# A change to a kernel

A Trainium2 kernel in raw Bass. Each change is traced through the code before it is run; then its result is given, and at the end why.

## The inputs

From the reference program:

~~~python
D_MODEL = 1024
BATCH = 1
SEQ = 512
DEPTH = 4
CHUNK = 64
N_MIXERS = 3
EPS = 1e-6
N_FOX = (DEPTH + 2) // 3
N_S5 = (DEPTH + 1) // 3
N_POOL = DEPTH // 3
FOX_HEADS = 16
FOX_HEAD_DIM = D_MODEL // FOX_HEADS
Q_BLOCK = 128
FOX_IN = 3 * D_MODEL + FOX_HEADS
FORGET_BIAS_CENTER = 3.0
S5_GROUP = 16
S5_GROUPS = D_MODEL // S5_GROUP
S5_STATE = 64
S5_DT_MIN = 1e-3
S5_DT_MAX = 1e-1
POOL_WINDOWS = (2, 4, 8, 16)
POOL_GROUPS = len(POOL_WINDOWS)
POOL_WIDTH = D_MODEL // POOL_GROUPS
D_FF = -(-8 * D_MODEL // (3 * 256)) * 256
F32 = jnp.float32
DEPTH_2 = 2
MLA_HEADS = 8
QK_NOPE_DIM = 64
QK_ROPE_DIM = 32
V_HEAD_DIM = 64
Q_LORA_RANK = 256
KV_LORA_RANK = 128
QK_HEAD_DIM = QK_NOPE_DIM + QK_ROPE_DIM
D_ATTN = MLA_HEADS * V_HEAD_DIM
ROPE_THETA = 10000.0
SSD_HEADS = 8
SSD_HEAD_DIM = 64
SSD_GROUPS = 2
SSD_STATE = 128
CONV_WIDTH = 4
CHUNK_2 = 128
D_SSD = SSD_HEADS * SSD_HEAD_DIM
D_CONV = D_SSD + 2 * SSD_GROUPS * SSD_STATE
D_MIX = D_ATTN + D_SSD
N_MOD = 6
def setup_inputs(seed=0):
    out = dict(first_inputs(seed))
    for name, value in second_inputs(seed + 1).items():
        if name != "x":
            out[name + "_2"] = value
    return out
def setup_inputs(seed=0):
    import zlib
    import numpy as np
    out = dict(_drawn_inputs(seed))
    spreads = {}
    factors = {'s5_a_re': 8.0,
     'pool_b': 8.0,
     'norm2_w_2': 2.722,
     'b_ada_2': 3.353,
     'q_a_norm_w_2': 8.0,
     'kv_a_norm_w_2': 8.0,
     'q_nope_norm_w_2': 8.0,
     'q_pe_norm_w_2': 8.0,
     'k_nope_norm_w_2': 8.0,
     'k_pe_norm_w_2': 8.0,
     'conv_b_2': 8.0,
     'd_skip_2': 3.04,
     'ssd_norm_w_2': 3.938}
    for name, (base, spread) in spreads.items():
        noise = np.random.default_rng([zlib.crc32(name.encode()), seed]).standard_normal(out[name].shape)
        drawn = base * np.exp(spread * noise) if base else spread * noise
        out[name] = __import__('jax').numpy.asarray(drawn.astype(out[name].dtype))
    for name, factor in factors.items():
        out[name] = (out[name] * factor).astype(out[name].dtype)
    return out
~~~

## The kernel

This version passes the check below. Parts that the changes do not touch are left out, as marked.

~~~python
from contextlib import ExitStack, contextmanager
import numpy as np
import concourse.bass as bass
from concourse import mybir
F32 = mybir.dt.float32
F32R = mybir.dt.float32r
BF16 = mybir.dt.bfloat16
I32 = mybir.dt.int32
ALU = mybir.AluOpType
ACT = mybir.ActivationFunctionType
AX = mybir.AxisListType
P = 128
S = 512
ST = S // P
D = 1024
DK = D // P
FF = 2816
FK = FF // P
EPS = 1e-6
FH = 16
G5, N5, C5 = 64, 64, 16
WINDOWS = (2, 4, 8, 16)
MH = 8
NOPE, ROPE = 64, 32
QH = NOPE + ROPE
# ... lines 26 to 30 left out
BIG = -1e30
SLOT = DK * 512
FH_K = FK // 2
# ... lines 34 to 39 left out
        self.sem = sem
        self.done = 0
    def at(self, n):
        return n + self.done
SEMAPHORES = """
    diag_ready rms_spread ada_in ada_summed ada_done
    w_hi_ready prod_done hi_ready
    h_ready turned sp_y sp_u sp_e sp_ln c_ready v_taken exp_ready pt_ready o_taken max_ready p_turned pv_done
    cm_ready q_staged k_staged ck_done logits_ready logits_taken quad_taken diff_ready pooled pads_clear
    biased s5_rows s5_step s5_loaded s5_act bin_ready cin_ready bt_ready bu_taken x_ready ct_ready5 y_taken
    b_turned c_turned bu_ready y_ready angles second_loaded sines conv_ready acs_ready
    cb_ready acsT_ready xdtd_ready bt_ready2 st_ready am_ready decay_ready xdt_ready l_ready sc_ready
# ... lines 52 to 58 stand in the diff
    return not isinstance(n, int) or n > 0
class Chain:
    def __init__(self, sem):
        self.sem, self.base, self.k = sem, 0, 0
    def __call__(self, eng, ins):
        self.k += 1
        ins.then_inc(self.sem, 1)
        eng.wait_ge(self.sem, self.base + self.k)
    @contextmanager
    def loop(self, eng, n, per):
# ... lines 69 to 75 left out
    at, n = {}, 0
    for name, rows in (("mix", 32), ("ffn", 32), ("final", 8), ("s5_d", 8), ("pool_b", 8), ("pool_s", 8)):
        at[name] = n
# ... lines 79 to 81 left out
        at[name] = n
        n += rows
    for name, rows in (("q_a", 4), ("kv_a", 2), ("conv_b", 16), ("ssd_n", 8), ("conv_w", 64), ("c", 8)):
        at[name] = n
# ... lines 86 to 88 left out
def shape_constants():
    ident = np.eye(P)
    rot = np.zeros((P, P))
    for i in range(ROPE // 2):
        rot[NOPE + ROPE // 2 + i, NOPE + i] = -1
        rot[NOPE + i, NOPE + ROPE // 2 + i] = 1
    last = np.zeros((P, P))
    last[P - 1] = 1
    future = np.where(np.arange(P)[None, :] > np.arange(P)[:, None], BIG, 0)
    half = (np.arange(P)[:, None] // N5 == (np.arange(P)[None, :] % 32) // C5).astype(float)
    rc = np.stack([1 / np.minimum(np.arange(16) + 1, w) for w in WINDOWS]).reshape(1, 64) * np.ones((P, 1))
    inv = (1.0 / (np.float32(10000.0) ** (np.arange(0, ROPE, 2, dtype=np.float32) / np.float32(ROPE)))).astype(np.float32)
    invc = np.zeros((P, 1))
    invc[NOPE:QH, 0] = np.tile(inv, 2)
# ... lines 103 to 109 stand in the diff
        n += v.shape[1]
    return at, np.concatenate(list(parts.values()), axis=1).astype(np.float32)
CONST_AT, CONSTS = shape_constants()
SPREAD = np.zeros((32, 2 * MH, QH), np.float32)
for _n in range(2 * MH):
    SPREAD[2 * _n, _n, :NOPE] = 1
    SPREAD[2 * _n + 1, _n, NOPE:] = 1
SPREAD = SPREAD.reshape(32, -1)
class Machine:
    def __init__(self, nc, ctx, d):
        self.nc, self.d, self.ctx = nc, d, ctx
        def sb(name, shape, dt=F32):
            return ctx.enter_context(nc.sbuf_tensor(name, shape, dt))
        base = nc.sbuf_base
        base = ((base() if callable(base) else base) + 31) // 32 * 32
        sb("arena", [P, (2 * DK + FK) * S + 4 * HALF_SLOT])
        def at(name, floats, shape, dt=F32):
            return nc.alloc_sbuf_tensor_at(name, shape, dt, offset=base + 4 * floats)
        self.h = at("hT", 0, [P, DK, S])
        self.act = at("act", DK * S, [P, FK, S])
        self.misc = at("misc", (DK + FK) * S, [P, 18 * S])
        self.h_hi = at("h_hi", 0, [P, DK, S], F32R)
        self.h_lo = at("h_lo", DK * S, [P, DK, S], F32R)
        self.a_hi = at("a_hi", 2 * DK * S, [P, FH_K, S], F32R)
        self.a_lo = at("a_lo", (2 * DK + FH_K) * S, [P, FH_K, S], F32R)
# ... lines 135 to 141 stand in the diff
        self.std = sb("std", [P, S])
        self.rstd = sb("rstd", [P, S])
        self.consts = sb("consts", [P, CONSTS.shape[1]])
        self.cols = sb("cols", [P, 384])
        self.mean_w = sb("mean_w", [P, P])
        self.ones = sb("ones", [P, P])
        self.identb = sb("identb", [P, P], BF16)
        self.futureb = sb("futureb", [P, P], BF16)
        self.pastb = sb("pastb", [P, P], BF16)
        self.eps = sb("eps", [P, 1])
# ... lines 152 to 161 left out
        self.gather = self.c("gather")
        self.spread = sb("spread", [32, 16 * QH])
        self.rowmask = sb("rowmask", [P, 4])
        self.ones16 = sb("ones16", [FH, S])
        self.small = sb("small", [P, 512])
        self.wf = sb("wf", [P, 2, DK, FH])
        self.mod = sb("mod", [P, 2, 48])
        self.tok_v = self.act[:, 0:8, :].rearrange("p a s -> p (a s)").rearrange("p (t d) -> p t d", t=ST)
        self.tok_out = self.act[:, 8:16, :].rearrange("p a s -> p (a s)").rearrange("p (t d) -> p t d", t=ST)
        self.ps = ctx.enter_context(nc.psum_tensor("ps", [P, 8, S], F32))
        self.w_in = [ctx.enter_context(nc.semaphore(f"w_in{i}")) for i in range(2)]
        self.chunk_done = ctx.enter_context(nc.semaphore("chunk_done"))
        self.counts = {name: Count(ctx.enter_context(nc.semaphore(name))) for name in SEMAPHORES}
        self.sem = {name: c.sem for name, c in self.counts.items()}
        self.dve = Chain(ctx.enter_context(nc.semaphore("dve_chain")))
        self.acts = Chain(ctx.enter_context(nc.semaphore("act_chain")))
        self.pool = Chain(ctx.enter_context(nc.semaphore("pool_chain")))
    def c(self, name):
        a, b = CONST_AT[name]
        return self.consts[:, a:b]
# ... lines 182 to 185 left out
    def at(self, name, n):
        return n + self.counts[name].done
    def loads(self, todo):
        def run(sp):
# ... lines 190 to 199 left out
    def load_one(self, sp, load, c0, j, slot, wait):
        aps = load(j, self.w[slot])
        if wait:
            sp.wait_ge(self.chunk_done, j + (c0 - 1))
        for dst, src in aps:
            sp.dma_start(dst, src).then_inc(self.w_in[slot], 32 // len(aps))
def finish(m, **totals):
    for name, n in totals.items():
        m.count(name).done += n
class Stage:
# ... lines 210 to 215 left out
    def vector(self, e): pass
    def scalar(self, e): pass
    def gpsimd(self, e): pass
    def end(self): pass
    def landed(self, pe, j, parity):
        if isinstance(j, int):
            pe.wait_ge(self.m.w_in[parity], 32 * ((self.c0 + j) // 2 + 1))
        else:
            i, u = j
            pe.wait_ge(self.m.w_in[parity], i * 32 + 32 * ((self.c0 + u) // 2 + 1))
# ... lines 226 to 241 left out
def val(j):
    return j if isinstance(j, int) else j[0] * 2 + j[1]
def par(j):
    return (j if isinstance(j, int) else j[1]) % 2
# ... lines 246 to 251 left out
            e.wait_ge(m.sem["sq_ready"], m.at("sq_ready", k + 1))
# ... lines 253 to 255 left out
            last.then_inc(m.sem["sq_used"], 1)
# ... lines 257 to 264 left out
                e.wait_ge(m.sem["sq_used"], m.at("sq_used", k - 1))
            nc.scalar.activation(m.sq[:, k % 2, :], m.x[:, k, :], ACT.Square).then_inc(m.sem["sq_ready"], 1)
        e.wait_ge(m.sem["sq_used"], m.at("sq_used", DK))
        nc.scalar.activation(m.rms[:], m.ps[:, 7, 0:ST], ACT.Sqrt, bias=m.eps[:, 0:1]).then_inc(m.sem["std_ready"], 1)
    def vector(self, e):
        m, nc = self.m, self.m.nc
        e.wait_ge(m.sem["std_ready"], m.at("std_ready", 1))
        m.dve(e, nc.vector.reciprocal(m.rms[:], m.rms[:]))
        for t in range(ST):
            nc.vector.tensor_scalar(m.diag[:, t, :], m.c("ident"), m.rms[:, t:t + 1], None, ALU.mult).then_inc(m.sem["diag_ready"], 1)
        e.wait_ge(m.sem["rms_spread"], m.at("rms_spread", 1))
    def end(self):
        finish(self.m, sq_ready=DK, sq_used=DK, std_ready=1, diag_ready=ST, rms_spread=1)
# ... lines 278 to 285 left out
                e.wait_ge(m.sem["h_scaled"], m.at("h_scaled", k + 1))
# ... lines 287 to 289 left out
    def vector(self, e):
        m, nc = self.m, self.m.nc
        self.stats.vector(e)
        out = m.sem["h_scaled" if self.shift else "h_ready"]
        for k in range(DK):
            nc.vector.scalar_tensor_tensor(self.dst(k), m.x[:, k, :], self.gain(k), m.ps[:, 6, :], ALU.mult, ALU.mult).then_inc(out, 1)
    def dst(self, k):
        return self.m.h[:, k, :]
    def end(self):
        self.stats.end()
        finish(self.m, h_ready=DK)
        if self.shift:
            finish(self.m, h_scaled=DK)
class GateUp(Stage):
# ... lines 304 to 308 left out
        self.src = w.rearrange("(k p) n -> p k n", p=P)
# ... lines 310 to 312 left out
    def tensor(self, e):
        m, nc = self.m, self.m.nc
        h_ready, taken = m.count("h_ready"), m.count("pair_taken")
# ... lines 316 to 330 left out
    def scalar(self, e):
        m, nc = self.m, self.m.nc
        taken, half = m.count("pair_taken"), m.count("half_ready")
# ... lines 334 to 342 left out
    def vector(self, e):
        m, nc = self.m, self.m.nc
        taken, half = m.count("pair_taken"), m.count("half_ready")
# ... lines 346 to 357 left out
    def end(self):
        if self.norm:
            self.norm.end()
        finish(self.m, pair_taken=self.n, half_ready=self.n)
class Project(Stage):
    def __init__(self, m, w, src, gate=None, turn=None, tok=None):
        super().__init__(m)
        self.tok = tok if tok is not None else m.tok_out
        self.srcs, self.gate, self.turn = src, gate, turn
# ... lines 367 to 372 left out
    def tensor(self, e):
        m, nc = self.m, self.m.nc
        taken = m.count("out_taken")
        if self.turn:
            for k in range(self.turn):
# ... lines 378 to 380 left out
                    last = nc.tensor.transpose(m.ps[:, 4 + k % 4, t * P:(t + 1) * P], self.tok[:, t, k * P:(k + 1) * P], m.c("ident"))
                last.then_inc(m.sem["turned"], 1)
        def chunk(j):
            slot = (self.c0 + par(j)) % 2
            self.landed(e, j, slot)
            if not (isinstance(j, int) and j < 2):
                e.wait_ge(taken.sem, val(j) + (taken.done - 1))
# ... lines 388 to 393 left out
            last.then_inc(m.chunk_done, 1)
        pairs(e, self.n, 2, chunk)
    def vector(self, e):
        m, nc = self.m, self.m.nc
        taken = m.count("out_taken")
        for k in range(self.turn or 0):
            e.wait_ge(m.sem["turned"], m.at("turned", k + 1))
            nc.vector.tensor_copy(m.h[:, k, :], m.ps[:, 4 + k % 4, :]).then_inc(m.sem["h_ready"], 1)
        def chunk(j):
            e.wait_ge(m.chunk_done, val(j) + (self.c0 + 1))
# ... lines 404 to 407 left out
            last.then_inc(taken.sem, 1)
        for j in range(self.n):
            chunk(j)
    def end(self):
        finish(self.m, out_taken=self.n, h_ready=self.turn or 0, turned=self.turn or 0)
class Softplus:
    def __init__(self, m, y, a, b, out):
        self.m, self.y, self.a, self.b, self.out = m, y, a, b, out
    def scalar(self, e):
# ... lines 417 to 419 left out
        nc.scalar.activation(self.a, self.a, ACT.Exp, scale=-1.0).then_inc(m.sem["sp_e"], 1)
# ... lines 421 to 434 left out
    def end(self):
        finish(self.m, sp_y=1, sp_e=1, sp_u=1, sp_ln=1)
class FoxV(Stage):
# ... lines 438 to 446 left out
    def tensor(self, e):
        m, nc = self.m, self.m.nc
        self.norm.tensor(e)
        for j in range(2):
            slot = (self.c0 + j) % 2
# ... lines 452 to 454 left out
                e.wait_ge(m.sem["sp_y"], m.at("sp_y", 1))
            for k in range(DK):
                if j == 0:
                    e.wait_ge(m.sem["h_ready"], m.at("h_ready", k + 1))
                for t in range(ST):
                    last = nc.tensor.matmul(m.ps[:, 4 * j + t, :], m.h[:, k, t * P:(t + 1) * P], v[:, k, :], start=k == 0, stop=k == DK - 1)
# ... lines 461 to 471 stand in the diff
        for j in range(2):
            e.wait_ge(m.chunk_done, self.c0 + j + 1)
# ... lines 474 to 479 stand in the diff
        e.wait_ge(m.chunk_done, self.c0 + 1)
        nc.vector.tensor_scalar(self.sp.y, m.ps[0:FH, 4, :], m.small[0:FH, self.l:self.l + 1], -1.0, ALU.add, ALU.mult).then_inc(m.sem["sp_y"], 1)
# ... lines 482 to 493 stand in the diff
        if j >= lag:
            return p, j - lag
        return (p - 1 if isinstance(p, int) else (p[0], p[1] - 1)), j - lag + self.per
    def s(self, p, j):
        return val(p) * self.per + j
    def setup_views(self):
        m = self.m
        v = m.misc
        self.lg = [v[:, i * S:(i + 1) * S] for i in (8, 9)]
        self.pb = [v[:, i * S:(i + 1) * S] for i in (10, 11)]
        self.pt = [v[:, i * S:(i + 1) * S] for i in (12, 13)]
        self.nm = m.small[:, 100:104]
        self.rs = m.small[:, 104:108]
        self.ri = m.small[:, 108:110]
    def logits(self, e, p, j):
        m, nc, s, t = self.m, self.m.nc, self.s(p, j), j % ST
        if due(s - 1):
            e.wait_ge(m.sem[self.taken], m.at(self.taken, s - 1))
        q, k = self.q(p, j), self.k(p, j)
        nc.tensor.matmul(m.ps[:, 4 + j % 2, 0:(t + 1) * P], q[:, t * P:(t + 1) * P], k[:, 0:(t + 1) * P], start=True, stop=False)
        nc.tensor.matmul(m.ps[:, 4 + j % 2, t * P:(t + 1) * P], m.identb[:], m.futureb[:], start=False, stop=True).then_inc(m.sem["logits_ready"], 1)
    def turn(self, e, p, j):
        m, nc, s, t = self.m, self.m.nc, self.s(p, j), j % ST
        e.wait_ge(m.sem["exp_ready"], m.at("exp_ready", s + 1))
        if due(s):
            e.wait_ge(m.sem["pt_ready"], m.at("pt_ready", s))
        for b in range(t + 1):
            last = nc.tensor.transpose(m.ps[:, 6, b * P:(b + 1) * P], self.pb[j % 2][:, b * P:(b + 1) * P], m.c("ident"))
        last.then_inc(m.sem["p_turned"], 1)
    def times_v(self, e, p, j):
        m, nc, s, t = self.m, self.m.nc, self.s(p, j), j % ST
        e.wait_ge(m.sem["pt_ready"], m.at("pt_ready", s + 1))
        if due(s):
            e.wait_ge(m.sem["o_taken"], m.at("o_taken", s))
# ... lines 528 to 530 left out
        last.then_inc(m.sem["pv_done"], 1)
    def exp(self, e, p, j):
        m, nc, s, t = self.m, self.m.nc, self.s(p, j), j % ST
        n = (t + 1) * P
        e.wait_ge(m.sem["max_ready"], m.at("max_ready", s + 1))
        if due(s - 1):
            e.wait_ge(m.sem["p_turned"], m.at("p_turned", s - 1))
        last = nc.scalar.activation(self.pb[j % 2][:, 0:n], self.logit_src(j)[:, 0:n], ACT.Exp, bias=self.nm[:, j % 4:j % 4 + 1],
                                    scale=self.scale, accum_out=self.rs[:, j % 4:j % 4 + 1])
        last.then_inc(m.sem["exp_ready"], 1)
    def copy_turned(self, e, p, j):
        m, nc, s, t = self.m, self.m.nc, self.s(p, j), j % ST
        e.wait_ge(m.sem["p_turned"], m.at("p_turned", s + 1))
        if due(s - 1):
            e.wait_ge(m.sem["pv_done"], m.at("pv_done", s - 1))
        nc.scalar.activation(self.pt[j % 2][:, 0:(t + 1) * P], m.ps[:, 6, 0:(t + 1) * P], ACT.Copy).then_inc(m.sem["pt_ready"], 1)
    def output(self, e, p, j):
        m, nc, s, t = self.m, self.m.nc, self.s(p, j), j % ST
        e.wait_ge(m.sem["pv_done"], m.at("pv_done", s + 1))
        m.dve(e, nc.vector.reciprocal(self.ri[:, j % 2:j % 2 + 1], self.rs[:, j % 4:j % 4 + 1]))
        nc.vector.tensor_scalar(self.out(p, j), m.ps[:, 7, (j % 2) * 64:(j % 2) * 64 + 64], self.ri[:, j % 2:j % 2 + 1], None, ALU.mult).then_inc(m.sem["o_taken"], 1)
    def run(self, e, chain, per, now, later, prologue):
# ... lines 553 to 569 left out
                    unit((i, 1 + u))
        for p in range(1 + 2 * n2, self.units):
            unit(p)
        for j in range(max(lag for lag, _ in later)):
            for lag, piece in later:
                if j < lag:
                    piece(e, *self.prev(self.units, j, lag))
# ... lines 577 to 698 stand in the diff
        self.norm, self.dst = norm, dst
        self.n = w.shape[1] // 512
        self.wv = w.rearrange("(k p) n -> p k n", p=P)
    def load(self, j, slot):
        return [(slot[:, 0:DK * 512].rearrange("p (k n) -> p k n", k=DK), self.wv[:, :, bass.ds(j * 512, 512)])]
    def tensor(self, e):
        m, nc = self.m, self.m.nc
        self.norm.tensor(e)
        for j in range(self.n):
            slot = (self.c0 + j) % 2
# ... lines 709 to 717 left out
            last.then_inc(m.chunk_done, 1)
# ... lines 719 to 721 left out
    def copies(self, e):
        m, nc = self.m, self.m.nc
        for j in range(self.n):
            e.wait_ge(m.chunk_done, self.c0 + j + 1)
            nc.scalar.activation(self.dst(j), m.ps[:, 4 * (j % 2):4 * (j % 2) + 4, :], ACT.Copy).then_inc(m.sem["quad_taken"], 1)
    def vector(self, e):
        self.norm.vector(e)
    def end(self):
        self.norm.end()
        finish(self.m, quad_taken=self.n)
class PoolMix(Stage):
# ... lines 733 to 738 left out
    def gpsimd(self, e):
        m = self.m
        m.nc.gpsimd.memset(m.misc[:, 0:4 * 544], 0.0).then_inc(m.sem["pads_clear"], 1)
    def tensor(self, e):
# ... lines 743 to 754 left out
        last.then_inc(m.chunk_done, 1)
    def scalar(self, e):
        m, nc = self.m, self.m.nc
        self.norm.scalar(e)
        for o in range(DK):
            if o < DK - 1:
                e.wait_ge(m.sem["pooled"], m.at("pooled", o + 1))
            else:
                e.wait_ge(m.chunk_done, self.c0 + 1)
            nc.scalar.activation(m.act[:, 8 + o, :], m.ps[:, o, :], ACT.Identity, bias=m.col("pool_b", o)).then_inc(m.sem["biased"], 1)
    def vector(self, e):
# ... lines 766 to 768 left out
        e.wait_ge(m.sem["pads_clear"], m.at("pads_clear", 1))
        bufs = [m.misc[:, i * 1088:(i + 1) * 1088].rearrange("p (a n) -> p a n", a=2) for i in range(2)]
        for g, w in enumerate(WINDOWS):
# ... lines 772 to 781 left out
            m.dve(e, nc.vector.tensor_tensor(dst[:, :, 0:16], a[:, :, 16:32], m.c("rc")[:, 16 * g:16 * g + 16].rearrange("p (a n) -> p a n", a=1).broadcast_to([P, 2, 16]), ALU.mult))
            nc.vector.scalar_tensor_tensor(dst[:, :, 16:512], a[:, :, 32:528], 1.0 / w, hg[:, :, 16:512], ALU.mult, ALU.subtract)
            nc.vector.tensor_tensor(dst[:, :, 0:16], dst[:, :, 0:16], hg[:, :, 0:16], ALU.subtract).then_inc(m.sem["diff_ready"], 1)
# ... lines 785 to 789 left out
    def end(self):
        self.norm.end()
        finish(self.m, pads_clear=1, diff_ready=4, pooled=DK - 1, biased=DK)
# ... lines 793 to 800 left out
    def vector(self, e): pass
    def end(self):
        finish(self.m, h_ready=DK)
def s5_buffers(m):
    v = {}
    at = 0
# ... lines 807 to 813 left out
class S5Prepare(Stage):
# ... lines 815 to 826 left out
    def tensor(self, e):
# ... lines 828 to 830 left out
        src = (b["a0"][0:32, 0:128], b["a0"][0:32, 128:256], b["a1"][0:32, 0:128])
        for i in range(3):
            last = nc.tensor.transpose(m.ps[:, 5, 32 * i:32 * i + 32], src[i], m.c("ident")[0:32, 0:32])
        last.then_inc(m.sem["turned"], 1)
# ... lines 835 to 858 left out
        e.wait_ge(m.sem["turned"], m.at("turned", 1))
# ... lines 860 to 866 left out
        for part in TURN_PARTS:
# ... lines 868 to 913 left out
    def end(self):
        finish(self.m, s5_loaded=16 * 7, s5_rows=1, turned=1, s5_step=2, s5_act=2)
# ... lines 916 to 928 left out
    def vector(self, e):
        self.prepare.rows(e)
        self.norm.vector(e)
        self.prepare.vector(e)
    def end(self):
        super().end()
        self.prepare.end()
class S5Scan(Stage):
# ... lines 937 to 945 left out
                last = nc.tensor.transpose(m.ps[:, 6, i * P:(i + 1) * P], self.tin()[i], m.c("ident"))
# ... lines 947 to 950 left out
                last = nc.tensor.transpose(m.ps[:, 7, i * P:(i + 1) * P], self.tin()[2 + i], m.c("ident"))
# ... lines 952 to 1022 left out
    def vector(self, e):
# ... lines 1024 to 1027 left out
        half = m.c("half").rearrange("p (r g c) -> p r g c", r=4, g=2)
# ... lines 1029 to 1031 left out
        def prep_b(q):
            for i, k in enumerate(("bbr", "bbi")):
                src = b[k].rearrange("p (i g c) -> p i g c", i=32, g=1)[:, bass.ds(q * 4, 4), :, :].broadcast_to([P, 4, 2, C5])
# ... lines 1035 to 1037 left out
            for i, k in enumerate(("btr", "bti")):
                src = m.ps[:, 6, i * P:(i + 1) * P].rearrange("p (a n) -> p a n", a=1).broadcast_to([P, 4, P])
                last = tt(b[k].rearrange("p (r n) -> p r n", r=4), rowm, src, ALU.mult)
            last.then_inc(m.sem["bt_ready"], 1)
        def prep_c(q):
            for i, k in enumerate(("cr", "ci")):
                src = b[k].rearrange("p (q a n) -> p q a n", q=8, a=1)[:, bass.ds(q, 1), :, :].rearrange("p q a n -> p (q a) n").broadcast_to([P, 2, N5])
# ... lines 1045 to 1048 left out
            stt(ct[1], m.ps[:, 7, P:2 * P], -1.0, m.c("half"), ALU.mult, ALU.mult).then_inc(m.sem["ct_ready5"], 1)
# ... lines 1050 to 1091 left out
    def end(self):
        n = 4 * DK
        finish(self.m, bin_ready=DK, cin_ready=DK, b_turned=DK, c_turned=DK, bt_ready=DK, ct_ready5=DK, bu_ready=n, bu_taken=n,
               x_ready=n, y_ready=n, y_taken=DK)
# ... lines 1096 to 1125 left out
    def vector(self, e):
        m, nc = self.m, self.m.nc
        e.wait_ge(m.sem["ada_done"], m.at("ada_done", self.n))
        flat = m.mod[:, :, :].rearrange("p l n -> p (l n)")[:, self.first:self.first + self.n]
        b = COL["b_ada"] + self.first
        m.dve(e, nc.vector.tensor_tensor(flat, m.ps[:, 4, 0:self.n], m.cols[:, b:b + self.n], ALU.add))
    def end(self):
        finish(self.m, ada_in=16 * self.n, ada_summed=self.n, ada_done=self.n)
class SecondSetup(Stage):
    def sync(self, e):
        m, d = self.m, self.m.d
        ld = m.count("second_loaded")
        with m.nc.allow_non_contiguous_dma(reason="short parameter vectors"):
# ... lines 1139 to 1146 left out
            for h in range(2):
                src = d["d_skip_2"].rearrange("l (t h) -> h (l t)", h=2)[h:h + 1, :].broadcast_to([64, 8])
# ... lines 1149 to 1166 left out
        for part in TURN_PARTS:
# ... lines 1168 to 1180 left out
    def end(self):
        finish(self.m, second_loaded=16 * 17, angles=1, sines=2)
# ... lines 1183 to 1191 left out
        self.tiles = [[(0, P), (P, P), (2 * P, P), (D_ZI - QH, QH)]] + [[(b * P, P) for b in range(4)]] * 3
# ... lines 1193 to 1196 left out
    def gpsimd(self, e):
        m = self.m
        m.nc.gpsimd.memset(self.pad[:, :, 0:3], 0.0).then_inc(m.sem["pads_clear"], 1)
# ... lines 1200 to 1229 left out
        e.wait_ge(m.sem["pads_clear"], m.at("pads_clear", 1))
# ... lines 1231 to 1255 left out
    def end(self):
        self.norm.end()
        self.sp.end()
        finish(self.m, quad_taken=4, conv_ready=8, pads_clear=1)
# ... lines 1260 to 1282 left out
        ident = m.c("ident")
        tr, mm = nc.tensor.transpose, nc.tensor.matmul
        ps = m.ps
# ... lines 1286 to 1300 left out
        for i, src in enumerate((self.dt, self.acs)):
# ... lines 1302 to 1306 left out
        mm(ps[:, 1, 0:32], m.c("last"), self.acsT, start=True, stop=True).then_inc(m.sem["last_spread"], 1)
# ... lines 1308 to 1416 left out
            ts(self.am[h % 2], self.acs, m.c("ident")[0:MH, h:h + 1], None, ALU.mult).then_inc(m.sem["am_ready"], 1)
# ... lines 1418 to 1456 left out
    def end(self):
        finish(self.m, cb_done=2, bt_done=2, xt_done=ST, acs_ready=1, cb_ready=2, rows_turned=1, acsT_ready=1, last_spread=1,
               xdtd_ready=ST - 1, bt_ready2=2, st_ready=ST - 1, st_done=ST - 1, am_ready=MH, decay_ready=1, xdt_ready=ST, l_ready=MH,
               bc_ready=MH, bm_ready=MH, sc_ready=MH, cth_ready=MH, y_gated=4, yh_done=MH, ysq_ready=4, ysq_used=4,
               a_ready=1, cd_ready=1, dec_arg=1, e_ready=MH, ystd_ready=2)
class LatentUp(Stage):
# ... lines 1463 to 1470 left out
        self.tok_v = mi[:, 4 * S:8 * S].rearrange("p (t n) -> p t n", t=ST)
        self.rs = [m.std, m.rstd]
        self.tmp = [mi[0:QH, 8 * S:9 * S], mi[0:QH, 9 * S:10 * S]]
        self.stat = mi[0:32, 10 * S:11 * S]
# ... lines 1475 to 1481 left out
        mm, ps = nc.tensor.matmul, m.ps
# ... lines 1483 to 1485 left out
        slot = self.c0 % 2
# ... lines 1487 to 1521 left out
            mm(ps[0:QH, 2 + n % 2, :], m.spread[:, n * QH:(n + 1) * QH], self.stat, start=True, stop=True).then_inc(m.sem["stat_spread"], 1)
# ... lines 1523 to 1564 left out
    def gpsimd(self, e):
        m, nc = self.m, self.m.nc
        for h in range(MH):
            nc.gpsimd.tensor_copy(self.item(MH + h)[NOPE:QH], self.kpe).then_inc(m.sem["kpe_copied"], 1)
        for n in range(self.ITEMS):
            e.wait_ge(m.sem["rot_done"], m.at("rot_done", n + 1))
            nc.gpsimd.tensor_tensor(self.item(n), self.item(n), m.rope[0:QH, 0, :], ALU.mult).then_inc(m.sem["cos_done"], 1)
# ... lines 1572 to 1595 left out
    def end(self):
        n = self.ITEMS
        finish(self.m, lsq_ready=3, lsq_used=3, raw_taken=n, raw_ready=n, lat_ready=3, lv_taken=ST, lv_done=ST - 1, stat_ready=1, normed=n,
               stat_spread=n, isq_ready=n, isq_used=n, rot_taken=n, rot_done=n, lstd_ready=2, kpe_copied=MH, stat_std=1, cos_done=n)
class LatentAttention(Attention):
    units = MH
    per = ST
    scale = 1.0
# ... lines 1604 to 1610 left out
    def q(self, p, j):
        return self.qs[par(p)]
    def k(self, p, j):
        return self.m.act[0:QH, bass.ds(val(p) + 12, 1), :].rearrange("p a s -> p (a s)")
    def v(self, p, j, b):
        return self.up.tok_v[:, b, bass.ds(val(p) * 64, 64)]
    def out(self, p, j):
        return self.tok[:, j, bass.ds(val(p) * 64, 64)]
    def tensor(self, e):
        m = self.m
        def now(p, j):
            if j == 0:
                e.wait_ge(m.sem["q_staged"], m.at("q_staged", val(p) + 1))
            self.logits(e, p, j)
        self.run(e, None, 0, now, [(1, self.turn), (2, self.times_v)], lambda: None)
    def logit_src(self, j):
        return self.m.ps[:, 4 + j % 2, :]
    def stage(self, e, p):
        m, nc = self.m, self.m.nc
        src = m.act[0:QH, bass.ds(val(p) + 4, 1), :].rearrange("p a s -> p (a s)")
        nc.scalar.activation(self.qs[par(p)], src, ACT.Copy, scale=QH ** -0.5).then_inc(m.sem["q_staged"], 1)
    def scalar(self, e):
        def now(p, j):
            self.exp(e, p, j)
            if j == 2 and not (isinstance(p, int) and p == self.units - 1):
                self.stage(e, p + 1 if isinstance(p, int) else (p[0], p[1] + 1))
        self.run(e, None, 0, now, [(1, self.copy_turned)], lambda: self.stage(e, 0))
    def vector(self, e):
        m, nc = self.m, self.m.nc
        def now(p, j):
            s, n = self.s(p, j), (j + 1) * P
            e.wait_ge(m.sem["logits_ready"], m.at("logits_ready", s + 1))
            nc.vector.tensor_reduce(self.nm[:, j % 4:j % 4 + 1], m.ps[:, 4 + j % 2, 0:n], AX.X, ALU.max, negate=True).then_inc(m.sem["max_ready"], 1)
        self.run(e, m.dve, self.per, now, [(2, self.output)], lambda: None)
    def end(self):
        self.finish_steps()
        finish(self.m, q_staged=self.units)
# ... lines 1648 to 1675 left out
    def end(self):
        self.stats.end()
        finish(self.m, h_ready=DK, h_scaled=DK, hi_ready=DK)
class Split(Stage):
# ... lines 1680 to 1693 left out
    def ahead(self, e, j, engine):
# ... lines 1695 to 1703 left out
        nxt = (j + 1 if isinstance(j, int) else (j[0], j[1] + 1)) if own else 0
# ... lines 1705 to 1723 left out
    def end(self):
        finish(self.m, prod_done=self.n, w_hi_ready=self.n - self.off() + (1 if self.after else 0))
# ... lines 1726 to 1759 left out
    def gpsimd(self, e):
        if self.ada:
            self.ada.gpsimd(e)
# ... lines 1763 to 1792 left out
    def end(self):
        super().end()
        if self.ada:
            self.ada.end()
        if self.norm:
            self.norm.end()
        finish(self.m, pair_taken=self.n, half_ready=self.n)
# ... lines 1800 to 1829 left out
    def end(self):
        super().end()
        finish(self.m, out_taken=self.n)
class Setup(Stage):
# ... lines 1834 to 1867 left out
    def gpsimd(self, e):
        m, nc = self.m, self.m.nc
        r = m.count("filled")
        nc.gpsimd.memset(m.act[:, 8, 0:384], 0.0).then_inc(r.sem, 1)
        for n, (buf, value) in enumerate(((m.mean_w, 1.0 / D), (m.ones, 1.0), (m.eps, EPS), (m.ones16, 1.0))):
            e.wait_ge(r.sem, n + 1)
            nc.gpsimd.memset(buf[:], value).then_inc(r.sem, 1)
    def tensor(self, e):
        m, nc = self.m, self.m.nc
        moved, taken = m.count("turned"), m.count("turn_taken")
# ... lines 1878 to 1894 left out
    def vector(self, e):
        m, nc = self.m, self.m.nc
        moved, taken = m.count("turned"), m.count("turn_taken")
# ... lines 1898 to 1902 left out
        for k in range(DK):
            e.wait_ge(moved.sem, moved.at(k + 1))
            nc.vector.tensor_copy(m.x[:, k, :], m.ps[:, k % 4, :]).then_inc(taken.sem, 1)
        e.wait_ge(moved.sem, moved.at(DK + 1))
        nc.vector.tensor_copy(m.cols[:], m.ps[:, 4, 0:384]).then_inc(taken.sem, 1)
    def end(self):
        finish(self.m, turned=DK + 1, turn_taken=DK + 1, x_loaded=16, params_loaded=16 * 21, filled=5)
class Store(Stage):
    def tensor(self, e):
        m, nc = self.m, self.m.nc
        moved, taken = m.count("turned"), m.count("turn_taken")
        for t in range(ST):
            for f in range(2):
                n = 2 * t + f
                if n >= 4:
                    e.wait_ge(taken.sem, taken.at(n - 3))
# ... lines 1919 to 1921 left out
    def vector(self, e):
        m, nc = self.m, self.m.nc
        moved, taken = m.count("turned"), m.count("turn_taken")
        for n in range(8):
            e.wait_ge(moved.sem, moved.at(n + 1))
            nc.vector.tensor_copy(m.act[:, n, :], m.ps[:, n % 4, :]).then_inc(taken.sem, 1)
    def sync(self, e):
        m = self.m
        taken, stored = m.count("turn_taken"), m.count("stored")
        out = m.d["out"].rearrange("a (t p) (f n) -> (a t) f p n", p=P, f=2)
        for n in range(8):
            e.wait_ge(taken.sem, taken.at(n + 1))
# ... lines 1934 to 1942 left out
    def vector(self, e): self.norm.vector(e)
    def end(self): self.norm.end()
# ... lines 1945 to 1983 left out
def swiglu(m, out, gate_up, down, norm, gate=None, units=None):
    parts = []
    for half in range(2):
        ada = AdaUnits(m, units + half * (FH_K + 1), FH_K + 1) if units is not None else None
        parts += [SplitGateUp(m, gate_up, half, None if half else norm, ada), SplitDown(m, down, half, gate)]
    for a, b in zip(parts, parts[1:]):
        a.after, b.before = b, a
    out += parts
def plan(m, d):
    out = []
    for l in range(4):
        mix = Norm(m, lambda k, l=l: m.col("mix", 8 * l + k))
# ... lines 1996 to 2002 stand in the diff
            out.append(S5Scan(m))
            out.append(GateUp(m, d["s5_w_glu"][0], D, Gelu(m), glu=True))
        else:
            out.append(PoolMix(m, mix))
        swiglu(m, out, d["ffn_w_gate_up"][l], d["ffn_w_down"][l], SplitNorm(m, lambda k, l=l: m.col("ffn", 8 * l + k)),
               units=l * 2 * (FH_K + 1))
    out.append(FinalNorm(m, Norm(m, lambda k: m.col("final", k))))
# ... lines 2010 to 2030 left out
def kernel(**inputs):
# ... lines 2032 to 2041 left out
    d["spread"] = nc.dram_tensor("in_spread", SPREAD.shape, F32, kind="ExternalInput").ap()
# ... lines 2043 to 2047 left out
~~~

## The check

Each version is built for the chip and then run in the instruction-level simulator with its race detector on. The run must end, and the outputs must be finite and agree with the reference within bounds. A version can fail by a data race, a semaphore race, a deadlock, NaN or inf, wrong values, a read of memory that it has not written, or a refusal by the build. The simulator fills memory that was never written with NaN and refuses most reads of bytes that still belong to an earlier tile.

## Change 1, to the kernel above

~~~diff
--- before.py
+++ after.py
@@ -52,7 +52,7 @@
     cth_ready y_gated ysq_ready cb_done bt_done last_spread dec_arg bc_ready bm_ready ysq_used e_ready yh_done
     a_ready rows_turned cd_ready xt_done st_done ystd_ready lsq_ready raw_taken lat_ready lv_taken stat_ready
     normed isq_ready rot_taken lsq_used raw_ready isq_used kpe_copied lv_done rot_done lstd_ready stat_std
-    cos_done stat_spread ct_ready filled sq_ready sq_used std_ready h_scaled pair_taken half_ready out_taken
+    cos_done stat_spread c_high p_scaled o_done sum_ready filled sq_ready sq_used std_ready h_scaled pair_taken half_ready out_taken
     x_loaded params_loaded turn_taken stored
 """.split()
 def due(n):
@@ -103,7 +103,9 @@
     gather = np.zeros((P, 62))
     gather[:NOPE, 30] = 1 / NOPE
     gather[NOPE:QH, 31] = 1 / ROPE
-    parts = dict(gather=gather, ident=ident, rot=rot, last=last, future=future, past=future.T, half=half, rc=rc, inv=invc)
+    sel = np.zeros((P, FH))
+    sel[:FH] = sel[32:32 + FH] = -np.eye(FH)
+    parts = dict(sel=sel, gather=gather, ident=ident, rot=rot, last=last, future=future, past=future.T, half=half, rc=rc, inv=invc)
     at, n = {}, 0
     for k, v in parts.items():
         at[k] = (n, n + v.shape[1])
@@ -135,7 +137,9 @@
         w0 = (2 * DK + FK) * S
         self.w_hi = [at(f"w_hi{i}", w0 + i * HALF_SLOT, [P, HALF_SLOT], F32R) for i in range(2)]
         self.w_lo = [at(f"w_lo{i}", w0 + (2 + i) * HALF_SLOT, [P, HALF_SLOT], F32R) for i in range(2)]
+        self.chl = at("chl", (DK + FK + 17) * S, [64, S], F32R)
         self.x = sb("xT", [P, DK, S])
+        self.sel = sb("sel", [64, FH], F32R)
         self.w = [sb(f"w{i}", [P, SLOT]) for i in range(2)]
         self.sg = sb("sg", [P, 2, 2, S])
         self.sq = sb("sq", [P, 2, S])
@@ -461,11 +465,6 @@
                 if j == 0:
                     f = nc.tensor.matmul(m.ps[0:FH, 4, :], m.wf[:, self.l, k, :], m.h[:, k, :], start=k == 0, stop=k == DK - 1)
             (f if j == 0 else last).then_inc(m.chunk_done, 1)
-        e.wait_ge(m.sem["c_ready"], m.at("c_ready", 1))
-        e.wait_ge(m.sem["v_taken"], m.at("v_taken", 1))
-        for t in range(ST):
-            last = nc.tensor.transpose(m.ps[:, 0, t * FH:(t + 1) * FH], m.misc[0:FH, 16 * S + t * P:16 * S + (t + 1) * P], m.c("ident")[0:FH, 0:FH])
-        last.then_inc(m.sem["turned"], 1)
     def scalar(self, e):
         m, nc = self.m, self.m.nc
         self.norm.scalar(e)
@@ -474,6 +473,13 @@
             nc.scalar.activation(m.tok_v[:, :, j * 512:(j + 1) * 512], m.ps[:, 4 * j:4 * j + 4, :], ACT.Copy).then_inc(m.sem["v_taken"], 1)
             if j == 0:
                 self.sp.scalar(e)
+        e.wait_ge(m.sem["c_ready"], m.at("c_ready", 1))
+        e.wait_ge(m.sem["pads_clear"], m.at("pads_clear", 1))
+        m.acts(e, nc.scalar.activation(m.sel[:], m.c("sel")[0:64, :], ACT.Copy))
+        nc.scalar.activation(m.chl[0:FH, :], m.misc[0:FH, 16 * S:17 * S], ACT.Copy).then_inc(m.sem["c_high"], 1)
+    def gpsimd(self, e):
+        m = self.m
+        m.nc.gpsimd.memset(m.chl[:].bitcast(F32), 0.0).then_inc(m.sem["pads_clear"], 1)
     def vector(self, e):
         m, nc = self.m, self.m.nc
         self.norm.vector(e)
@@ -482,12 +488,12 @@
         e.wait_ge(m.sem["sp_y"], m.at("sp_y", 1))
         self.sp.vector(e)
         nc.vector.tensor_tensor_scan(m.misc[0:FH, 16 * S:17 * S], m.ones16[0:FH, :], self.sp.out, 0.0, ALU.mult, ALU.subtract).then_inc(m.sem["c_ready"], 1)
-        e.wait_ge(m.sem["turned"], m.at("turned", 1))
-        nc.vector.tensor_copy(m.small[:, 16:16 + ST * FH], m.ps[:, 0, 0:ST * FH]).then_inc(m.sem["ct_ready"], 1)
+        e.wait_ge(m.sem["c_high"], m.at("c_high", 1))
+        m.dve(e, nc.vector.tensor_tensor(m.chl[32:32 + FH, :], m.misc[0:FH, 16 * S:17 * S], m.chl[0:FH, :].bitcast(F32), ALU.subtract))
     def end(self):
         self.norm.end()
         self.sp.end()
-        finish(self.m, v_taken=2, c_ready=1, turned=1, ct_ready=1)
+        finish(self.m, v_taken=2, c_ready=1, c_high=1, pads_clear=1)
 class Attention(Stage):
     taken = "exp_ready"
     def prev(self, p, j, lag):
@@ -577,122 +583,168 @@
     def finish_steps(self):
         n = self.units * self.per
         finish(self.m, logits_taken=n, logits_ready=n, exp_ready=n, pt_ready=n, p_turned=n, o_taken=n, pv_done=n, max_ready=n)
-class FoxAttention(Attention):
-    n = units = FH // 2
-    per = 2 * ST
-    scale = 1.0
-    taken = "logits_taken"
+class FoxAttention(Stage):
+    n = FH // 2
     def __init__(self, m, l):
         super().__init__(m)
-        self.l = l
         self.wv = m.d["fox_w_in"][l].rearrange("(k p) n -> p k n", p=P)
-        self.setup_views()
         v = m.misc
         self.qs = [v[:, i * S:(i + 1) * S] for i in (0, 1)]
         self.ks = [v[:, i * S:(i + 1) * S] for i in (2, 3)]
-        self.ck = [[v[:, (4 + 2 * i + h) * S:(5 + 2 * i + h) * S] for h in range(2)] for i in range(2)]
-        self.cm = [v[0:FH, i * S:(i + 1) * S] for i in (14, 15)]
-        self.c16 = v[0:FH, 16 * S:17 * S]
+        start = [0, 128, 384, 768]
+        self.pb = [[v[:, (4 + 3 * i) * S + start[t]:(4 + 3 * i) * S + start[t] + (t + 1) * P] for t in range(ST)] for i in range(2)]
+        self.pt = [v[:, (10 + 3 * i) * S:(10 + 3 * i) * S + 1280] for i in range(2)]
+        self.nm, self.rs, self.ri = m.small[:, 100:108], m.small[:, 108:116], m.small[:, 116:124]
+    PT_AT = [0, 512, 1024, 896]
     def load(self, j, slot):
         v = slot[:, 0:DK * 256].rearrange("p (k g n) -> p k g n", k=DK, g=2)
         return [(v[:, :, g, :], self.wv[:, :, bass.ds(j * P + g * D, P)]) for g in range(2)]
-    def q(self, p, j):
-        h = j // ST * 64
-        return self.qs[par(p)][h:h + 64, :]
-    def k(self, p, j):
-        h = j // ST * 64
-        return self.ks[par(p)][h:h + 64, :]
-    def v(self, p, j, b):
-        return self.m.tok_v[:, b, bass.ds(val(p) * P + (j // ST) * 64, 64)]
-    def out(self, p, j):
-        return self.m.tok_out[:, j % ST, bass.ds(val(p) * P + (j // ST) * 64, 64)]
-    def logit_src(self, j):
-        return self.lg[j % 2]
-    def nxt(self, p):
-        return p + 1 if isinstance(p, int) else (p[0], p[1] + 1)
+    def stat(self, buf, s, t):
+        i = 4 * (s % 2) + t
+        return buf[:, i:i + 1]
     def project(self, e, p, ks):
         m, nc = self.m, self.m.nc
-        slot = (self.c0 + par(p)) % 2
+        if p >= self.n:
+            return
+        slot = (self.c0 + p) % 2
         v = m.w[slot][:, 0:DK * 256].rearrange("p (k g n) -> p k g n", k=DK, g=2)
         for k in ks:
             if k == 0:
                 self.landed(e, p, slot)
+                if p:
+                    e.wait_ge(m.sem["q_staged"], m.at("q_staged", p))
+                    e.wait_ge(m.sem["k_staged"], m.at("k_staged", p))
             for g in range(2):
                 last = nc.tensor.matmul(m.ps[:, g, :], v[:, k, g, :], m.h[:, k, :], start=k == 0, stop=k == DK - 1)
             if k == DK - 1:
                 last.then_inc(m.chunk_done, 1)
-    def spread(self, e, p):
-        m, nc = self.m, self.m.nc
-        e.wait_ge(m.sem["cm_ready"], m.at("cm_ready", val(p) + 1))
-        for h in range(2):
-            last = nc.tensor.matmul(m.ps[:, 2 + h, :], m.ones[0:FH, :], self.cm[h], start=True, stop=True)
-        last.then_inc(m.sem["ck_done"], 1)
+    def logits(self, e, s, t):
+        m, nc, i = self.m, self.m.nc, ST * s + t
+        p, h, n = s // 2, 64 * (s % 2), (t + 1) * P
+        if t == 0 and s % 2 == 0:
+            e.wait_ge(m.sem["q_staged"], m.at("q_staged", p + 1))
+            e.wait_ge(m.sem["k_staged"], m.at("k_staged", p + 1))
+        if i >= 2:
+            e.wait_ge(m.sem["exp_ready"], m.at("exp_ready", i - 1))
+        out = m.ps[:, 2 + t % 2, 0:n]
+        nc.tensor.matmul(out, m.sel[:, s:s + 1].broadcast_to([64, P]), m.chl[:, 0:n], start=True, stop=False)
+        nc.tensor.matmul(out, self.qs[p % 2][h:h + 64, t * P:n], self.ks[p % 2][h:h + 64, 0:n], start=False, stop=False)
+        nc.tensor.matmul(m.ps[:, 2 + t % 2, t * P:n], m.identb[:], m.futureb[:], start=False, stop=True).then_inc(m.sem["logits_ready"], 1)
+    def turn(self, e, s, t):
+        m, nc, i = self.m, self.m.nc, ST * s + t
+        e.wait_ge(m.sem["p_scaled"], m.at("p_scaled", i + 1))
+        if t == 0 and s:
+            e.wait_ge(m.sem["pt_ready"], m.at("pt_ready", 3 * s))
+        for b in range(t + 1):
+            at = self.PT_AT[b] + (t - b) * P
+            last = nc.tensor.transpose(m.ps[:, 4 + at // S, at % S:at % S + P], self.pb[s % 2][t][:, b * P:(b + 1) * P], m.c("ident"))
+        if t == ST - 1:
+            last.then_inc(m.sem["p_turned"], 1)
+    def times_v(self, e, s):
+        m, nc = self.m, self.m.nc
+        e.wait_ge(m.sem["pt_ready"], m.at("pt_ready", 3 * (s + 1)))
+        if s % 2 == 0 and s:
+            e.wait_ge(m.sem["o_taken"], m.at("o_taken", s // 2))
+        h = 64 * (s % 2)
+        for b in range(ST):
+            n = (ST - b) * P
+            last = nc.tensor.matmul(m.ps[h:h + 64, 7, b * P:S], m.tok_v[:, b, s * 64:s * 64 + 64], self.pt[s % 2][:, self.PT_AT[b]:self.PT_AT[b] + n], start=b == 0, stop=b == ST - 1)
+        last.then_inc(m.sem["pv_done"], 1)
     def tensor(self, e):
         m = self.m
-        split = {0: (0, 1), 1: (2, 3), 2: (4,), 3: (5,), 4: (6,), 5: (7,)}
-        def prologue():
-            self.project(e, 0, range(DK))
-            self.spread(e, 0)
-        def now(p, j):
-            if j == 0:
-                e.wait_ge(m.sem["q_staged"], m.at("q_staged", val(p) + 1))
-                e.wait_ge(m.sem["k_staged"], m.at("k_staged", val(p) + 1))
-            self.logits(e, p, j)
-            if not (isinstance(p, int) and p == self.units - 1):
-                self.project(e, self.nxt(p), split.get(j, ()))
-                if j == 6:
-                    self.spread(e, self.nxt(p))
-        self.run(e, None, 0, now, [(1, self.turn), (2, self.times_v)], prologue)
-    def stage_act(self, e, p):
-        m, nc = self.m, self.m.nc
-        e.wait_ge(m.chunk_done, val(p) + (self.c0 + 1))
-        nc.scalar.activation(self.qs[par(p)], m.ps[:, 0, :], ACT.Copy, scale=64 ** -0.5)
-        e.wait_ge(m.sem["ck_done"], m.at("ck_done", val(p) + 1))
-        for h in range(2):
-            last = nc.scalar.activation(self.ck[par(p)][h], m.ps[:, 2 + h, :], ACT.Copy)
-        last.then_inc(m.sem["q_staged"], 1)
+        self.project(e, 0, range(DK))
+        for s in range(FH):
+            pieces = ((0,), (1,), (2,), (3,)) if s % 2 == 0 else ((4, 5), (6, 7), (), ())
+            for t in range(ST):
+                self.logits(e, s, t)
+                if t == 0 and s >= 2:
+                    self.times_v(e, s - 2)
+                self.project(e, s // 2 + 1, pieces[t])
+                if s:
+                    self.turn(e, s - 1, t)
+        self.times_v(e, FH - 2)
+        for t in range(ST):
+            self.turn(e, FH - 1, t)
+        self.times_v(e, FH - 1)
+    def stage_q(self, e, p):
+        m, nc = self.m, self.m.nc
+        e.wait_ge(m.chunk_done, self.c0 + p + 1)
+        if p >= 2:
+            e.wait_ge(m.sem["logits_ready"], m.at("logits_ready", 2 * ST * (p - 1)))
+        nc.scalar.activation(self.qs[p % 2], m.ps[:, 0, :], ACT.Copy, scale=64 ** -0.5).then_inc(m.sem["q_staged"], 1)
+    def stage_k(self, e, p):
+        m, nc = self.m, self.m.nc
+        e.wait_ge(m.chunk_done, self.c0 + p + 1)
+        if p >= 2:
+            e.wait_ge(m.sem["logits_ready"], m.at("logits_ready", 2 * ST * (p - 1)))
+        nc.vector.tensor_copy(self.ks[p % 2], m.ps[:, 1, :]).then_inc(m.sem["k_staged"], 1)
+    def turned(self, e, s, copy, part):
+        m = self.m
+        e.wait_ge(m.sem["p_turned"], m.at("p_turned", s + 1))
+        if s >= 2:
+            e.wait_ge(m.sem["pv_done"], m.at("pv_done", s - 1))
+        n = 256 if part == 2 else S
+        copy(self.pt[s % 2][:, part * S:part * S + n], m.ps[:, 4 + part, 0:n]).then_inc(m.sem["pt_ready"], 1)
     def scalar(self, e):
-        def now(p, j):
-            self.exp(e, p, j)
-            if j == 6 and not (isinstance(p, int) and p == self.units - 1):
-                self.stage_act(e, self.nxt(p))
-        self.run(e, None, 0, now, [(1, self.copy_turned)], lambda: self.stage_act(e, 0))
-    def masked_c(self, e, p):
-        m, nc = self.m, self.m.nc
-        if due(val(p)):
-            e.wait_ge(m.sem["ck_done"], m.at("ck_done", val(p)))
-        for h in range(2):
-            last = nc.vector.tensor_scalar(self.cm[h], self.c16, m.c("ident")[0:FH, bass.ds(val(p) * 2 + h, 1)], None, ALU.mult)
-        last.then_inc(m.sem["cm_ready"], 1)
-    def stage_dve(self, e, p):
-        m, nc = self.m, self.m.nc
-        e.wait_ge(m.chunk_done, val(p) + (self.c0 + 1))
-        nc.vector.tensor_copy(self.ks[par(p)], m.ps[:, 1, :]).then_inc(m.sem["k_staged"], 1)
-    def vector(self, e):
-        m, nc = self.m, self.m.nc
-        def prologue():
-            self.masked_c(e, 0)
-            self.stage_dve(e, 0)
-        def now(p, j):
-            s, t, n = self.s(p, j), j % ST, (j % ST + 1) * P
-            if j == 0:
-                e.wait_ge(m.sem["q_staged"], m.at("q_staged", val(p) + 1))
-            e.wait_ge(m.sem["logits_ready"], m.at("logits_ready", s + 1))
-            if due(s - 1):
-                e.wait_ge(m.sem["exp_ready"], m.at("exp_ready", s - 1))
-            cq = m.small[:, bass.ds(val(p) * 2 + (16 + t * FH + j // ST), 1)]
-            nc.vector.scalar_tensor_tensor(self.lg[j % 2][:, 0:n], m.ps[:, 4 + j % 2, 0:n], cq, self.ck[par(p)][j // ST][:, 0:n], ALU.add, ALU.subtract).then_inc(m.sem["logits_taken"], 1)
-            e.wait_ge(m.sem["logits_taken"], m.at("logits_taken", s + 1))
-            nc.vector.tensor_reduce(self.nm[:, j % 4:j % 4 + 1], self.lg[j % 2][:, 0:n], AX.X, ALU.max, negate=True).then_inc(m.sem["max_ready"], 1)
-            if not (isinstance(p, int) and p == self.units - 1):
-                if j == 4:
-                    self.masked_c(e, self.nxt(p))
-                if j == 6:
-                    self.stage_dve(e, self.nxt(p))
-        self.run(e, m.dve, self.per, now, [(2, self.output)], prologue)
-    def end(self):
-        self.finish_steps()
-        finish(self.m, q_staged=self.n, k_staged=self.n, cm_ready=self.n, ck_done=self.n)
+        m, nc = self.m, self.m.nc
+        copy = lambda out, src: nc.scalar.activation(out, src, ACT.Copy)
+        self.stage_q(e, 0)
+        for s in range(FH):
+            for t in range(ST):
+                i = ST * s + t
+                e.wait_ge(m.sem["max_ready"], m.at("max_ready", i + 1))
+                if s >= 2:
+                    e.wait_ge(m.sem["p_turned"], m.at("p_turned", s - 1))
+                nc.scalar.activation(self.pb[s % 2][t], m.ps[:, 2 + t % 2, 0:(t + 1) * P], ACT.Exp, bias=self.stat(self.nm, s, t),
+                                     accum_out=self.stat(self.rs, s, t)).then_inc(m.sem["exp_ready"], 1)
+                if s % 2 and t == 1 and s // 2 + 1 < self.n:
+                    self.stage_q(e, s // 2 + 1)
+            if s:
+                self.turned(e, s - 1, copy, 1)
+        self.turned(e, FH - 1, copy, 1)
+    def gpsimd(self, e):
+        m, nc = self.m, self.m.nc
+        for i in range(ST * FH):
+            s, t = divmod(i, ST)
+            e.wait_ge(m.sem["sum_ready"], m.at("sum_ready", i + 1))
+            nc.gpsimd.tensor_scalar(self.pb[s % 2][t], self.pb[s % 2][t], self.stat(self.ri, s, t), None, ALU.mult).then_inc(m.sem["p_scaled"], 1)
+    def vector(self, e):
+        m, nc = self.m, self.m.nc
+        copy = nc.vector.tensor_copy
+        def reciprocal(i):
+            s, t = divmod(i, ST)
+            e.wait_ge(m.sem["exp_ready"], m.at("exp_ready", i + 1))
+            if s >= 2:
+                e.wait_ge(m.sem["p_scaled"], m.at("p_scaled", i - 7))
+            nc.vector.reciprocal(self.stat(self.ri, s, t), self.stat(self.rs, s, t)).then_inc(m.sem["sum_ready"], 1)
+        def output(p):
+            e.wait_ge(m.sem["pv_done"], m.at("pv_done", 2 * p + 2))
+            copy(m.act[:, 8 + p, :], m.ps[:, 7, :]).then_inc(m.sem["o_taken"], 1)
+        self.stage_k(e, 0)
+        for s in range(FH):
+            for t in range(ST):
+                i = ST * s + t
+                e.wait_ge(m.sem["logits_ready"], m.at("logits_ready", i + 1))
+                if s >= 2:
+                    e.wait_ge(m.sem["exp_ready"], m.at("exp_ready", i - 7))
+                nc.vector.tensor_reduce(self.stat(self.nm, s, t), m.ps[:, 2 + t % 2, 0:(t + 1) * P], AX.X, ALU.max, negate=True).then_inc(m.sem["max_ready"], 1)
+                if i:
+                    reciprocal(i - 1)
+                if s % 2 and t == 1 and s // 2 + 1 < self.n:
+                    self.stage_k(e, s // 2 + 1)
+            if s >= 2 and s % 2:
+                output(s // 2 - 1)
+            if s:
+                self.turned(e, s - 1, copy, 0)
+                self.turned(e, s - 1, copy, 2)
+        reciprocal(ST * FH - 1)
+        self.turned(e, FH - 1, copy, 0)
+        self.turned(e, FH - 1, copy, 2)
+        output(self.n - 1)
+    def end(self):
+        n = ST * FH
+        finish(self.m, logits_ready=n, exp_ready=n, max_ready=n, sum_ready=n, p_scaled=n, p_turned=FH, pt_ready=3 * FH, pv_done=FH, o_taken=self.n,
+               q_staged=self.n, k_staged=self.n)
 class Linear(Stage):
     def __init__(self, m, w, norm, dst):
         super().__init__(m)
@@ -1996,7 +2048,7 @@
         if l % 3 == 0:
             out.append(FoxV(m, l // 3, mix))
             out.append(FoxAttention(m, l // 3))
-            out.append(Project(m, d["fox_w_out"][l // 3], lambda k: m.h[:, k, :], turn=DK))
+            out.append(Project(m, d["fox_w_out"][l // 3], lambda k: m.act[:, 8 + k, :]))
         elif l == 1:
             four = lambda j: m.act[:, 4 * j:4 * j + 4, :]
             out.append(S5In(m, d["s5_w_in"][0], mix, four))
~~~

### Trace

1. The diff, hunk by hunk.
- Semaphores: `ct_ready` goes; `c_high`, `p_scaled`, `o_done`, `sum_ready` come.
- Constants: `sel` [128,16], minus identity on rows 0..15 and 32..47.
- Memory: `chl` [64,512] F32R at arena slice `DK+FK+17` (misc slice 17); `sel` [64,16] F32R.
- `FoxV.tensor`: the transposes of c and their waits on `c_ready`, `v_taken` go.
- `FoxV.scalar`/`gpsimd`: copies into `sel` and `chl[0:16]`; memset of `chl`; `pads_clear`, `c_high`.
- `FoxV.vector`: subtract into `chl[32:48]`; new totals.
- `FoxAttention` rewritten: banks 0,1 projections, 2,3 logits, 4..6 turned P, 7 output; misc slices 0..3 q/k, 4..9 `pb`, 10..15 `pt`; `small[:,100:124]`.
- `plan`: `Project` reads `act[:, 8+k]`, no `turn`.

2. Who writes `chl` before the logits matmul reads 64 partitions of it? GpSimd memsets all of it, incrementing `pads_clear`. ScalarE waits `c_ready` 1 and `pads_clear` 1, writes rows 0..15, increments `c_high`. VectorE waits `c_high` 1, then writes rows 32..47; both SBUF inputs start at partition 0, the same quadrant. `sel[0:64]` is written whole. Misc slice 16 (c) and slice 17 (`chl`) do not overlap. The lines that build `Softplus` buffers and the order between stages are left out.

3. Operand legality. `m.chl[:].bitcast(F32)` is written as F32 and rows 16..31, 48..63 are then read as F32R by the matmul. The VectorE subtract has an F32R output. The stationary operand `m.sel[:, s:s + 1].broadcast_to([64, P])` has a free step of 0. On F32R producers and on zero-step weights the Trainium skill does not say. These remain open risks at build; no printed line shows a refusal.

4. Values. The matmul gives out[m,n] = -(hi[s,n] + lo[s,n]) = -c[s,n]. The old code added `cq` as well, which is constant along a row and cancels in the softmax. `pb` starts 0,128,384,768 with widths 128..512 end at 1280, inside 1536. `PT_AT` places blocks at 0..512, 512..896, 1024..1280, 896..1024: disjoint, and `turned` copies 512, 512, 256 columns, all written. Layout is consistent.

5. Banks 2 and 3, across engines. `logits` at i waits `exp_ready` i-1, so exp i-2 on the same bank is complete; that exp waited `max_ready` i-1, so the reduce is complete too. Reduce i waits `logits_ready` i+1; exp i waits `max_ready` i+1. No two engines meet on a bank here.

6. Banks 2 and 3, within TensorE. At s=0: matmul one has K rows 0..63 (`sel`, `chl`), matmul two rows 0..63 (`h`=0), matmul three rows 0..127. One row tile for the two 64-row matmuls. At s=1, `h = 64`: matmul one still starts at partition 0 with 64 rows, matmul two reads `qs[0][64:128]` and `ks[0][64:128]`, row tile 64. Both write `m.ps[:, 2, 0:128]`, all 128 partitions, back to back. Is there a wait between them? Matmul one carries no `then_inc`, and nothing stands between the lines. The Trainium skill, "PSUM — Partial Sum Buffer", states that different row tiles cannot access one bank at the same time, that software must synchronise them, and that such writes into one bank and quadrant were measured to collide. The Trainium skill, "TensorE: Matmul & The Clock Gate", states that matmuls in distinct row groups run concurrently, starting about 4 ns apart; program order of start and end does not keep them from overlapping. In the old code the 64-row matmul was followed only by a full 128-row one. This pair is new and occurs at every odd s, first at i=4.

7. `pt_ready` is incremented by two engines: ScalarE part 1, VectorE parts 0 and 2. `turn(s,0)` waits 3s; `times_v(s)` waits 3(s+1). Can round s+1 increments fill the count of round s? They wait `p_turned` s+2, incremented by `turn(s+1,3)`, behind `turn(s+1,0)`, which waited 3(s+1). In `tensor`, `times_v(s-2)` stands at loop s, t=0, before `turn(s-1,0)`; both wait 3(s-1). At loop 2: wait 3, met only by round 0's three copies. Tail: `times_v(14)` waits 45, `turn(15,0)` 45, `times_v(15)` 48. Each count has one set of increments.

8. Banks 4..6 and `pt`. Transposes of s wait for all copies of s-1 (step 7). Copies wait `p_turned` s+1; ScalarE reads bank 5, VectorE banks 4 and 6. Overwrite of `pt[s%2]` waits `pv_done` s-1. `pb[s%2]` overwrite by exp waits `p_turned` s-1. `nm`, `ri` rewrites wait i-7; `rs` at i follows `p_turned` s-1, behind `p_scaled`, behind `sum_ready`. These close.

9. Bank 7. `times_v(2p)` writes partitions 0..63, `times_v(2p+1)` 64..127; `start=True` clears only the quadrants written. b=0 covers columns 0..511, later b accumulate. `output(p)` waits `pv_done` 2p+2; `times_v(2p+2)` waits `o_taken` p+1, and the odd one follows behind it. Output goes to `act[:, 8+p]`, clear of `tok_v` in `act[:, 0:8]`.

10. Deadlock? Loop 3, t=0: `times_v(1)` needs `pt_ready` 6, issued at the end of loop 2 on VectorE and ScalarE, after `turn(1,3)` in TensorE loop 2. Loop 4: `times_v(2)` waits `o_taken` 1; `output(0)` stands at the end of VectorE loop 3 and needs `pv_done` 2, given in loop 3. `turn(s-1,3)` needs `p_scaled` 4s, from `reciprocal(4s-1)` after reduce (s,0), available. `project(1)` waits `q_staged` 1 from the prologue; it ends at s=1, t=1, and `stage_q(1)` follows exp 5. No cycle appears.

11. Removed waits. `v_taken` 1 and `c_ready` on TensorE went with the transposes; `project(0)` writes banks 0,1 and `logits` reads `chl` with no wait on VectorE's subtract other than `k_staged`, which follows `m.dve` on that engine. Bank 0 after the `tok_v` copy depends on the stage order, whose lines are left out.

12. Weighing. Semaphore counts, slots, layout and values close. The open build risks of step 3 would come first but rest on no printed rule. The fault that the printed lines show is step 6: two TensorE writes from row tiles 0 and 64 into one bank with no wait, on every schedule, first at s=1, t=0. The forecast is a PSUM bank conflict reported as a data race.

Verdict before the run: it fails with a data race (chance of passing: 30 in 100).

### Result

The version failed with a data race.

~~~text
PsumBankConflict: PSUM bank conflict (core 0): PE WRITE(ps) and the earlier PE WRITE(ps) both use PSUM bank 2, partitions 0-31, and nothing orders them: the earlier instruction is PE instruction #180 and engine PE is only synchronized with PE instructions through #172. PSUM collision: two Tensor Engine matmuls from different row tiles (stationary operands at SBUF partitions 0 and 64, tiling mode 64x128) write the same PSUM bank quadrant (partitions 0-127 and 0-127) without ordering. The PE array runs different row tiles of one tiling mode concurrently; on trn2 this is NRT error 1004 (PSUM_COLLISION) at 4 or more fp32 columns per matmul and silently wrong sums at 1-2 columns.
Prior Instruction I-644 :  PE Matmult wait:S[exp_ready]>=3 out=[dt.float32@ps_set+1024:[[4096, 128], [1, 128]]] in=[dt.float32r@chl_60_set:[[512, 64], [1, 128]], dt.float32r@sel_set+1:[[16, 64], [0, 128]]] start_tensor_calc=True stop_tensor_calc=False tile_size=(64, 128) tile_position=(0, 0) 
Current Instruction I-645 :  PE Matmult out=[dt.float32@ps_set+1024:[[4096, 128], [1, 128]]] in=[dt.float32@misc_51_set+590848:[[9216, 64], [1, 128]], dt.float32@misc_51_set+589824:[[9216, 64], [1, 128]]] start_tensor_calc=False stop_tensor_calc=False tile_size=(64, 128) tile_position=(64, 0) 
~~~

## Trying a fix

Step 6 found this. PE instruction #180, `I-644`, is the `sel`/`chl` matmul at row tile 0; `I-645` reads `qs`/`ks` at row tile 64, mode 64x128, into bank 2. `exp_ready` >= 3 is the wait of i=4. Widening `sel` and `chl` to 128 partitions, zeros below, removes the competing row tile.

~~~diff
--- before.py
+++ after.py
@@ -138,7 +138,7 @@
         self.w_hi = [at(f"w_hi{i}", w0 + i * HALF_SLOT, [P, HALF_SLOT], F32R) for i in range(2)]
         self.w_lo = [at(f"w_lo{i}", w0 + (2 + i) * HALF_SLOT, [P, HALF_SLOT], F32R) for i in range(2)]
-        self.chl = at("chl", (DK + FK + 17) * S, [64, S], F32R)
+        self.chl = at("chl", (DK + FK + 17) * S, [P, S], F32R)
         self.x = sb("xT", [P, DK, S])
-        self.sel = sb("sel", [64, FH], F32R)
+        self.sel = sb("sel", [P, FH], F32R)
         self.w = [sb(f"w{i}", [P, SLOT]) for i in range(2)]
         self.sg = sb("sg", [P, 2, 2, S])
@@ -476,5 +476,5 @@
         e.wait_ge(m.sem["c_ready"], m.at("c_ready", 1))
         e.wait_ge(m.sem["pads_clear"], m.at("pads_clear", 1))
-        m.acts(e, nc.scalar.activation(m.sel[:], m.c("sel")[0:64, :], ACT.Copy))
+        m.acts(e, nc.scalar.activation(m.sel[:], m.c("sel"), ACT.Copy))
         nc.scalar.activation(m.chl[0:FH, :], m.misc[0:FH, 16 * S:17 * S], ACT.Copy).then_inc(m.sem["c_high"], 1)
     def gpsimd(self, e):
@@ -628,5 +628,5 @@
             e.wait_ge(m.sem["exp_ready"], m.at("exp_ready", i - 1))
         out = m.ps[:, 2 + t % 2, 0:n]
-        nc.tensor.matmul(out, m.sel[:, s:s + 1].broadcast_to([64, P]), m.chl[:, 0:n], start=True, stop=False)
+        nc.tensor.matmul(out, m.sel[:, s:s + 1].broadcast_to([P, P]), m.chl[:, 0:n], start=True, stop=False)
         nc.tensor.matmul(out, self.qs[p % 2][h:h + 64, t * P:n], self.ks[p % 2][h:h + 64, 0:n], start=False, stop=False)
         nc.tensor.matmul(m.ps[:, 2 + t % 2, t * P:n], m.identb[:], m.futureb[:], start=False, stop=True).then_inc(m.sem["logits_ready"], 1)
~~~

The first matmul now fills all 128 rows, so only the q/k matmul is a 64-row tile in each logits group; the old kernel already put a 64-row and a full matmul in one bank. The GpSimd memset covers all of `chl`, and `sel` is zero from row 48 on, so the sum is unchanged. Slice 17 keeps its columns and `sel` its row width. The remaining risk is partitions 64 to 127 of slice 17 being used in left-out lines, or a later fault hidden by this one. Chance of passing: 82 in 100.

The patched version passed the check.

The run confirms that a full 128-row matmul followed by a 64-row one in the same bank passes the check, an order with no wait that the old `logits` did not have; the patched version was not run on a chip. The patch cures the fault, adds no wait and keeps the whole change. It gives up only partitions 64 to 127 of slice 17 and of `sel`. No left-out use of those partitions showed as a fault. No other printed place needs the same mend.

## Why change 1 failed

The Trainium skill, "PSUM — Partial Sum Buffer", decides the case: different row tiles of one tiling mode must not write one bank and quadrant at once, and software must order them. With 128 columns a chip would be harmed too, by error 1004 on trn2. Before the change, the 64-row matmul in `logits` shared its group only with the full `identb` one, and waits on `logits_taken` separated the groups in one bank.

The trace in hindsight. The forecast was right, by the right cause: step 6 decided it, and step 12 also named how the check would report it. The runs settle step 3 for the build and the simulator: the F32R writes and the zero-step stationary operand were accepted, and the patched version keeps both; on the chip they are not run. Steps 2 and 11 left open the order between stages, which rests on left-out lines; the patched version keeps that code, and the check finds no fault there. The trace named no second fault, and none showed.

To carry over. When a matmul with fewer than 128 contraction rows is added to an accumulation group, list the start partition and row count of each neighbouring matmul into the same PSUM bank, for every parity of the loop index. Two matmuls from different row tiles of one tiling mode that write the same bank and quadrant, such as 64-row ones starting at partitions 0 and 64, need, for example, a wait or an explicit drain between them, separate banks or quadrants, or one of them widened to 128 rows with zeros in the added rows.
